# A change to a kernel

A Trainium2 kernel in raw Bass. Each change is traced through the code before it is run; then its result is given, and at the end why.

## The inputs

From the reference program:

~~~python
D_MODEL = 1024
BATCH = 1
SEQ = 512
DEPTH = 2
N_A_LAYERS = max(1, DEPTH // 2)
N_B_LAYERS = DEPTH - N_A_LAYERS
DIFF_HEADS = 8
DIFF_QK_DIM = 64
DIFF_V_DIM = 2 * DIFF_QK_DIM
T5_BUCKETS = 32
T5_MAX_DISTANCE = 128
MLA_HEADS = 16
MLA_QK_NOPE = 128
MLA_QK_ROPE = 64
MLA_V_DIM = 128
MLA_Q_LORA = 512
MLA_KV_LORA = 256
ROPE_BASE = 10000.0
D_FF = 2816
CONV_WIDTH = 3
PLE_DIM = 256
Q_BLOCK = 128
RMS_EPS = 1e-6
NEG_INF = -1e30
POS_OFFSET_MAX = 1024
DEPTH_2 = 1
HEAD_DIM = 64
NSA_HEADS = 8
NSA_KV_HEADS = 2
NSA_GROUP = NSA_HEADS // NSA_KV_HEADS
CMP_BLOCK = 32
CMP_STRIDE = 16
CMP_HIDDEN = 256
SLC_BLOCK = 64
N_SELECT = 16
WINDOW = 512
NSA_Q_BLOCK = 64
N_BRANCH = 3
CONV_CHANNELS = 256
CONV_WIDTH_2 = 31
GLA_HEADS = 4
GLA_KEY_DIM = 128
GLA_VALUE_DIM = 256
GLA_GATE_RANK = 16
GLA_TAU = 16.0
GLA_CHUNK = 64
REL_BUCKETS = 32
REL_MAX_DIST = 128
D_FF_2 = -(-8 * D_MODEL // (3 * 256)) * 256
EPS = 1e-6
NEG = -1e30
BIG = 1e30
D_IN = sum(IN_SPLITS)
def setup_inputs(seed=0):
    out = dict(first_inputs(seed))
    for name, value in second_inputs(seed + 1).items():
        if name != "x":
            out[name + "_2"] = value
    return out
def setup_inputs(seed=0):
    import zlib
    import numpy as np
    out = dict(_drawn_inputs(seed))
    spreads = {}
    factors = {'a_lam_k1': 8.0,
     'a_lam_q2': 8.0,
     'kv_norm': 4.376,
     'ckv_norm': 4.806,
     'k_nope_norm': 8.0,
     'k_pe_norm': 8.0,
     'b_cq_norm': 8.0,
     'b_q_nope_norm': 8.0,
     'b_q_pe_norm': 8.0,
     'ffn_conv_b': 3.396,
     'ple_norm': 5.78,
     'mix_norm_g_2': 2.68,
     'cmp_pos_k_2': 8.0,
     'cmp_w1_k_2': 3.303,
     'cmp_b1_k_2': 64.0,
     'cmp_w2_k_2': 3.269,
     'cmp_pos_v_2': 15.627,
     'cmp_b1_v_2': 64.0,
     'conv_b_2': 23.45,
     'conv_ln_g_2': 22.548,
     'conv_ln_b_2': 64.0,
     'gla_b_alpha_2': 8.0,
     'gla_norm_g_2': 7.083,
     'ple_norm_g_2': 200.0,
     'ffn_norm_g_2': 8.0,
     'p_2': 3.754,
     'ple_w_gate_2': 5.343,
     'ple_w_proj_2': 3.758}
    for name, (base, spread) in spreads.items():
        noise = np.random.default_rng([zlib.crc32(name.encode()), seed]).standard_normal(out[name].shape)
        drawn = base * np.exp(spread * noise) if base else spread * noise
        out[name] = jnp.asarray(drawn.astype(out[name].dtype))
    for name, factor in factors.items():
        out[name] = (out[name] * factor).astype(out[name].dtype)
    return out
~~~

## The kernel

This version passes the check below. Parts that the changes do not touch are left out, as marked.

~~~python
import math
from collections import namedtuple
from contextlib import ExitStack
import concourse.bass as bass
import numpy as np
from concourse import mybir
P = 128
S = 512
D = 1024
DC = D // P
NQ = S // P
FF = 2816
FC = FF // P
# ... lines 14 to 22 left out
CMPB, CMPS, HID = 32, 16, 256
NCMP = S // CMPS - CMPB // CMPS + 1
# ... lines 25 to 27 left out
SLOT, RING = 12 * P, 3
# ... lines 29 to 38 left out
STREAM = [
    ("a_qkv", 3 * AH, (DC, DC), (1, 1)), ("a_wo", DC, (DC, DC), (1, 1)),
    ("ffn0_in", 2 * FC, (DC, DC), (1, 1)), ("ffn0_out", 2 * DC, (FC // 2, FC // 2), (1, 1)),
    ("ple0", DC, (DC + 2, DC + 2), (2, 2)),
    ("b_dkv", 3, (DC, DC), (1, 1)), ("b_dq", 4, (DC, DC), (1, 1)), ("b_pair", 2 * B_PAIRS, (12, 8), (3, 4)),
# ... lines 44 to 46 left out
    ("c_in", 23, (DC, DC), (1, 1)), ("c_cmp", 8, (8, 8), (1, 1)), ("c_out", DC, (DC, DC), (1, 1)),
    ("ffn2_in", 2 * FC, (DC, DC), (1, 1)), ("ffn2_out", 2 * DC, (FC // 2, FC // 2), (1, 1)),
    ("ple2", DC, (DC + 2, DC + 2), (2, 2)),
]
GROUP, TILE, PER = {}, {}, {}
GROUP_END, GROUPS = [], []
_g = _t = 0
for _n, _c, _b, _per in STREAM:
    GROUP[_n], TILE[_n], PER[_n] = _g, _t, _per
    _g += _c
    for _k in range(_c):
        _t += _per[_k % 2]
        GROUP_END.append(_t)
        GROUPS.append((_n, GROUP[_n], _b))
NORM = {n: i for i, n in enumerate(
    ["attn0", "ffn0", "ple0", "attn1", "ffn1", "ple1", "mix2", "ffn2", "ple2", "final"])}
RESIDUALS = ["a_wo", "ffn0_out", "b_wo", "ffn1_out", "c_out", "ffn2_out"]
SIGNALS = """
consts_in x_in positions_in lam_in table_in p_in extra_in stage_end h_squared squares_added h_rounded h_gained h_gained2 h_summed
r_logged r_ready hi_made weights_split out_rounded out_split p_split tile_done tile_taken residual_added out_stored setup_step lam_dots lam_exps bias_built
# ... lines 67 to 77 left out
""".split()
# ... lines 79 to 119 left out
def build_program(nc, a, out):
    with ExitStack() as ctx:
# ... lines 122 to 139 left out
        slots, w_lo = sb("slots", P, RING, SLOT, rounded="w_lo")
        w_hi = nc.alloc_sbuf_tensor_at("w_hi", [P, RING, SLOT], F32R, offset=top[0]); top[0] += 4 * RING * SLOT
# ... lines 142 to 167 left out
        at = DC * S
# ... lines 169 to 204 left out
        at = DC * S
# ... lines 206 to 223 left out
        at = 0
# ... lines 225 to 246 left out
        at = c_gl
# ... lines 248 to 253 left out
        at = DC * S + 23 * S + 2 * (S + CW - 1) + 2 * S
# ... lines 255 to 265 left out
        landed = [sem(f"weights_landed_in_slot{k}") for k in range(RING)]
# ... lines 267 to 275 left out
        def ring(n):
            name, first, blocks = GROUPS[n]
            return n % RING, slice(0, blocks[(n - first) % 2] * P)
        @block.sync
        def _(sp):
# ... lines 281 to 303 left out
            for n, (name, first, blocks) in enumerate(GROUPS):
                k = n - first
                slot, at_ = ring(n)
                if n >= RING:
                    sp.wait_ge(q.tile_done, GROUP_END[n - RING])
                sp.dma_start(slots[:, slot, at_], a["w_" + name][k, :, at_]).then_inc(landed[slot], 16)
                if n == 0:
                    load_x()
                if name == "a_qkv" and k == 2:
                    a_bias_by_distance()
                if name == "c_in" and k == 2:
# ... lines 315 to 317 left out
        def _(pe):
# ... lines 319 to 321 left out
            def weights(name, k, i=0):
                n = GROUP[name] + k + i
                pe.wait_ge(q.weights_split, n + 1)
                return w_hi[:, n % RING, :], w_lo[:, n % RING, :]
            def tile(t, parity, w, first, rhs):
                wait(pe, q.tile_taken, t - 1)
                for k, (x_hi, x_lo) in enumerate(rhs):
                    hi, lo = (p_[:, (first + k) * P:(first + k + 1) * P] for p_ in w)
# ... lines 330 to 335 left out
            def first_tile(norm, name, rhs, gained=None):
                w, t = weights(name, 0), TILE[name]
                gained, n = gained or (q.h_gained, DC * NORM[norm] if norm else 0)
                wait(pe, q.tile_taken, t - 1)
                for c, (x_hi, x_lo) in enumerate(rhs):
# ... lines 341 to 346 left out
                if norm:
                    norm_sums(norm)
            def linear(name, rhs, groups, ready=None, norm=None, first=True):
# ... lines 350 to 357 left out
                if norm:
                    first_tile(norm, name, rhs[0])
                if norm or not first:
                    turn_(0, (1,))
                for i in range(1 if norm or not first else 0, groups // 2):
# ... lines 363 to 368 left out
            def ple(n):
                name = f"ple{n}"
# ... lines 371 to 386 left out
            def ffn_products(n):
                linear(f"ffn{n}_in", (gs, gs), 2 * FC, norm=f"ffn{n}")
                hidden, half = parts(f_hi, f_lo, FC), FC // 2
                linear(f"ffn{n}_out", (hidden[:half], hidden[half:]), 2 * DC,
                       [(q.f_through, FC * n + half), (q.f_through, FC * n + FC)])
            def output_products(name, n, rhs, halves):
                pe.wait_ge(q.tile_taken, TILE[name] - 1)
                first_tile(None, name, rhs[:DC], (q.out_split, n))
                linear(name, (rhs[:DC], rhs[DC:]) if halves else (rhs, rhs), (1 + halves) * DC,
                       [(q.out_split, n + len(rhs))] * 2, first=False)
            def ffn(n):
# ... lines 398 to 405 left out
            def a_step(s, par, proj, attn, tail):
                def lin_(j):
                    if isinstance(s, int) and s == 0 and j == 0:
                        first_tile("attn0", "a_qkv", gs)
                    elif proj:
                        w = weights("a_qkv", 3 * par + j, 3 * (s - par))
                        tile(TILE["a_qkv"] + 3 * s + j, (TILE["a_qkv"] + 3 * par + j) % 2, w, 0, gs)
# ... lines 413 to 423 left out
                def sums(j):
                    if proj:
# ... lines 426 to 431 left out
                if proj:
                    lin_(0)
                if tail:
                    pe.wait_ge(q.a_osquared, s - 1)
                    pe.wait_ge(q.a_logged, 2 * s if proj or attn else 2 * AH)
# ... lines 437 to 444 left out
                if proj:
                    pe.wait_ge(q.tile_taken, TILE["a_qkv"] + 3 * s + 3)
# ... lines 447 to 450 left out
                if attn:
# ... lines 452 to 457 left out
                    pe.wait_ge(q.a_vcopied, s + 1 if proj else AH)
# ... lines 459 to 466 left out
            ffn(0)
            end_stage(pe, 3)
            ple(0)
# ... lines 470 to 477 left out
            for name, n, rhs in (("b_dkv", 3, parts(b_g2_hi, b_g2_lo, DC)), ("b_dq", 4, gs)):
                for k in range(n):
                    t = TILE[name] + k
                    if t == TILE["b_dkv"]:
# ... lines 482 to 491 left out
            def b_step(s, par, proj, attn):
                cq, ck = parts(b_cq_hi, b_cq_lo, 4), parts(b_ckv_hi, b_ckv_lo, 2)
                at_ = (0, 4, 8, 0, 2, 4, 6)
                def lin_(j):
                    if proj:
                        t = TILE["b_pair"] + 7 * par + j
                        w = weights("b_pair", int(j >= 3), 2 * s)
                        tile(TILE["b_pair"] + 7 * s + j, t % 2, w, at_[j], cq if j < 3 else ck)
# ... lines 500 to 519 left out
                def product(x):
                    if attn:
# ... lines 522 to 525 left out
                        else:
                            pe.wait_ge(q.b_vcopied, 2 * s + 2 if proj else 2 * B_PAIRS)
# ... lines 528 to 532 left out
                def turn_values(x):
                    if proj:
                        pe.wait_ge(q.tile_taken, TILE["b_pair"] + 7 * s + 6 + x)
# ... lines 536 to 542 left out
                def sums(j):
                    if proj:
# ... lines 545 to 551 left out
                if proj:
# ... lines 553 to 561 left out
            ffn(1)
            end_stage(pe, 7)
            ple(1)
            end_stage(pe, 8)
            mix = parts(c_mix_hi, g_lo, DC)
            linear("c_in", (mix, mix), 23, norm="mix2")
# ... lines 568 to 577 left out
            for k in range(8):
                w = weights("c_cmp", k)
                pe.wait_ge(q.zp_made, 16)
                t = TILE["c_cmp"] + k
# ... lines 582 to 603 left out
            for kv in range(2):
                for t in range(4):
                    for i in range(NQ):
                        hd = 4 * kv + t
                        at_ = (t * NQ + i) * NCMP
                        mm = pe.matmul(scores[:, kv, at_:at_ + NCMP], c_z[64 * kv:64 * kv + 64, t, i * P:(i + 1) * P],
# ... lines 610 to 713 left out
            output_products("c_out", DC + BH, gs, 0)
            end_stage(pe, 13)
            ffn_products(2)
            end_stage(pe, 14)
            ple(2)
            end_stage(pe, 15)
            norm_sums("final")
# ... lines 721 to 734 stand in the diff
            def remainder(hi, lo, gain, c, n, signal):
                ve.wait_ge(q.h_rounded, n + c + 1)
                ve.scalar_tensor_tensor(out=lo[:, c, :], in0=h[:, c, :], scalar=vec[:, bass.ds(VEC[gain] + c, 1)],
                                        in1=hi[:, c, :].bitcast(F32), op0=ALU.mult, op1=ALU.subtract)\
                    .then_inc(signal, 1)
            def gains(name):
# ... lines 741 to 744 left out
            def add_square(norm, c):
                n = NORM[norm]
                ve.wait_ge(q.h_squared, DC * n + c + 1)
                wait(ve, q.squares_added, (DC - 1) * n + c - 1)
                ve.tensor_tensor(sq_sum, sq_sum, sq_last, ALU.add).then_inc(q.squares_added, 1)
            def chunks(step, norm, gain=None, hi=None, lo=None, signal=None, then=None):
                n = rounded[0]
                def one(i, k):
                    c = 2 * i + k
                    done = step(i, k)
                    if gain:
                        ve.wait_ge(*done)
                        rounding(hi, gain, c)
                    if not (isinstance(c, int) and c < 2):
                        add_square(norm, c - 1)
                    if lo:
                        remainder(hi, lo, gain, c, n, signal)
                    if then:
                        then(c)
                one(0, 0)
                one(0, 1)
                if norm == "mix2":
                    c_bias_rows()
                for i in range(1, DC // 2):
                    one(i, 0)
                    one(i, 1)
                rounded[0] += DC if gain else 0
            def out_lows(n, src, hi, lo, chunks):
                for k in chunks:
                    ve.wait_ge(q.out_rounded, n + k + 1)
                    ve.tensor_tensor(lo[:, k, :], src[:, k, :], hi[:, k, :].bitcast(F32), ALU.subtract)\
                        .then_inc(q.out_split, 1)
            def residual(name, norm, *gain):
                t, halves = TILE[name], name in ("ffn0_out", "ffn1_out", "ffn2_out", "b_wo")
                def add(i, k):
                    for u in range(1 + halves):
                        j = 2 * k + u if halves else k
                        at_ = t + (4 if halves else 2) * i + j
                        ve.wait_ge(q.tile_done, at_ + 1)
                        if u:
                            ve.wait_ge(q.tile_taken, at_)
# ... lines 786 to 795 stand in the diff
            def bias_of_any_positions():
                def built(ins, value):
                    ins.then_inc(q.bias_built, 1)
                    ve.wait_ge(q.bias_built, value)
                built(ve.tensor_scalar(a_tab, a_tab, AQK ** 0.5, None, ALU.mult), 1)
                built(ve.tensor_tensor(a_diff[:, AH:], a_tab[:, AH:], a_tab[:, 0:(BUCKETS - 1) * AH], ALU.subtract), 2)
                for i in range(NQ):
                    ve.tensor_scalar(a_dist[:, OFF[i]:OFF[i] + LEN[i]], posf[:, 0:LEN[i]], -1.0, posq[:, i:i + 1],
                                     ALU.mult, ALU.add).then_inc(q.bias_built, 1)
                    for hd in range(AH):
                        ve.tensor_scalar(a_bias[:, hd, OFF[i]:OFF[i] + LEN[i]], maskt[:, S - LEN[i]:S],
                                         a_tab[:, hd:hd + 1], None, ALU.add).then_inc(q.bias_built, 1)
                base = 2 + NQ * (1 + AH)
                with ve.Fori(0, BUCKETS - 1) as b:
# ... lines 810 to 813 left out
                    for hd in range(AH):
                        ve.scalar_tensor_tensor(out=a_bias[:, hd, :], in0=a_mask, scalar=a_diff[:, bass.ds(AH * b + AH + hd, 1)],
                                                in1=a_bias[:, hd, :], op0=ALU.mult, op1=ALU.add).then_inc(q.bias_built, 1)
                ve.wait_ge(q.bias_built, base + (1 + AH) * (BUCKETS - 1))
            def hidden(n, i, u, k):
                at_ = 2 * FC * n + 4 * i + 2 * u
                ve.tensor_tensor(f_c[:, k, :], f_c[:, k, :], f_sg[:, u, :], ALU.mult).then_inc(q.f_split, 1)
                ve.wait_ge(q.f_split, at_ + 1)
                ve.tensor_copy(f_hi[:, 2 * i + u, :], f_c[:, k, :]).then_inc(q.f_split, 1)
                ve.wait_ge(q.f_split, at_ + 2)
                ve.tensor_tensor(f_lo[:, 2 * i + u, :], f_c[:, k, :], f_hi[:, 2 * i + u, :].bitcast(F32), ALU.subtract)\
                    .then_inc(q.f_through, 1)
            def conv_ffn(n):
                if n == 0:
                    gains("ffn0")
                ve.wait_ge(q.r_ready, NORM[f"ffn{n}"] + 1)
                t0, f0 = TILE[f"ffn{n}_in"], 2 * FC * n
                def pair(i, u):
                    for j in range(2):
                        k = 2 * u + j
                        w = VEC[f"conv{n}"] + 4 * k + 16 * i
                        ve.wait_ge(q.tile_done, t0 + k + 1 + 4 * i)
# ... lines 836 to 842 stand in the diff
                        ve.wait_ge(q.f_conv, 2 * f0 + 2 * k + 1 + 8 * i)
                        ve.scalar_tensor_tensor(out=f_c[:, k, :], in0=f_u[:, k, 0:S], scalar=vec[:, w:w + 1],
                                                in1=f_c[:, k, :], op0=ALU.mult, op1=ALU.add).then_inc(q.f_conv, 1)
                        if j == 0 and 2 * i + u:
                            gated_(2 * i + u - 1)
                def gated_(p):
# ... lines 849 to 857 left out
                residual(f"ffn{n}_out", f"ple{n}", f"ple{n}", g_hi, g_lo, q.h_gained)
# ... lines 859 to 863 left out
            def ple(n, norm, *gain):
# ... lines 865 to 867 left out
                ve.tensor_tensor(p_lo[:, :, :], p_in_t[:, :, :], p_hi[:, :, :].bitcast(F32), ALU.subtract).then_inc(q.p_split, 1)
                ve.wait_ge(q.r_ready, NORM[f"ple{n}"] + 1)
                t0, g0 = TILE[f"ple{n}"], DC * n
                def one(i, j):
                    b = j
                    ve.wait_ge(q.tile_done, t0 + 2 * j + 1 + 4 * i)
                    ve.tensor_tensor(p_gp[:, b, :], lin[:, (t0 + 2 * j) % 2, :], r[:, :], ALU.mult)\
                        .then_inc(q.tile_taken, 1)
                    ve.wait_ge(q.tile_done, t0 + 2 * j + 2 + 4 * i)
# ... lines 877 to 883 stand in the diff
                    return q.residual_added, g0 + j + 1 + 2 * i
                chunks(one, norm, *gain)
            steps = [0]
            def did(ins):
                steps[0] += 1
                ins.then_inc(q.setup_step, 1)
# ... lines 890 to 896 stand in the diff
            ve.wait_ge(q.x_in, 16 * DC)
            for c in range(DC):
                rounding(g_hi, "attn0", c)
                if c:
# ... lines 901 to 907 stand in the diff
                did(ve.tensor_copy(posq, posq_i[:, :]))
                did(ve.tensor_tensor(a_step_ok, posf[:, 1:S], posf[:, 0:S - 1], ALU.subtract))
                did(ve.tensor_scalar(a_step_ok, a_step_ok, 1.0, None, ALU.is_equal))
                did(ve.tensor_reduce(regular[:, 0:1], a_step_ok, AX.X, ALU.min))
                did(ve.tensor_copy(regular_i[:, :], regular[:, 0:1]))
                ve.wait_ge(q.lam_in, 16)
                for x in range(2):
                    did(ve.tensor_tensor(a_lam[:, 4, :], a_lam[:, 2 * x, :], a_lam[:, 2 * x + 1, :], ALU.mult))
                    did(ve.tensor_reduce(lamd[:, x:x + 1], a_lam[:, 4, :], AX.X, ALU.add))
                ve.sem_inc(q.lam_dots, 1)
            def angles():
# ... lines 919 to 921 left out
                did(ve.tensor_scalar(k_, ang, 1 / (2 * math.pi), 12582912.0, ALU.mult, ALU.add))
                did(ve.tensor_scalar(k_, k_, 12582912.0, None, ALU.subtract))
                for part in turn_parts:
                    did(ve.scalar_tensor_tensor(out=ang, in0=k_, scalar=-part, in1=ang, op0=ALU.mult, op1=ALU.add))
                did(ve.tensor_scalar(sinb[:, :], ang, PI_IN, -PI_IN, ALU.min, ALU.max))
                did(ve.tensor_scalar(ang, ang, math.pi / 2, None, ALU.add))
                did(ve.tensor_scalar(k_, ang, math.pi, -2 * math.pi, ALU.is_gt, ALU.mult))
                did(ve.tensor_tensor(ang, ang, k_, ALU.add))
                did(ve.tensor_scalar(ang, ang, PI_IN, -PI_IN, ALU.min, ALU.max))
                ve.sem_inc(q.lam_dots, 1)
            def lam_and_bias():
                ve.wait_ge(q.lam_exps, 1)
                did(ve.tensor_tensor(nlam, lame[:, 1:2], lame[:, 0:1], ALU.subtract))
                did(ve.tensor_scalar(nlam, nlam, LAM_INIT, None, ALU.subtract))
                did(ve.tensor_scalar(asub, v1("a_sub"), 1.0 - LAM_INIT, None, ALU.mult))
                ve.wait_ge(q.g_read, 16 * NQ)
                in_a_row = ve.value_load(regular_i[0:1, 0:1])
                with ve.If(in_a_row < 1):
                    bias_of_any_positions()
            ve.wait_ge(q.r_ready, 1)
            def a_step(s, par, proj, attn, tail):
                hd = s - 1
# ... lines 944 to 950 stand in the diff
                        ve.wait_ge(q.a_scored, n + 1)
                        wait(ve, q.a_turned, n - 3)
                        bias = a_bias[:, hd, OFF[i]:OFF[i] + LEN[i]] if isinstance(hd, int) else \
                            a_bias[:, bass.ds(hd, 1), OFF[i]:OFF[i] + LEN[i]].rearrange("p a l -> p (a l)")
                        for x in range(2):
                            ve.tensor_tensor_reduce(out=a_sc[:, i, x, 0:LEN[i]], in0=scores[:, x, 0:LEN[i]], in1=bias,
                                                    scale=-(AQK ** -0.5), scalar=3e38, op0=ALU.add, op1=ALU.min,
                                                    accum_out=nmax[:, 2 * i + x:2 * i + x + 1]).then_inc(q.a_biased, 1)
                def weights_(k):
                    if attn:
                        n, i = 4 * hd + k, NQ - 1 - k
                        d = den[:, 2 * i:2 * i + 2]
                        ve.wait_ge(q.a_exped, 2 * n + 2)
                        ve.reciprocal(d, d).then_inc(q.a_recip, 1)
                        ve.wait_ge(q.a_recip, 2 * n + 1)
                        ve.tensor_tensor(d[:, 1:2], d[:, 1:2], nlam, ALU.mult).then_inc(q.a_recip, 1)
                        ve.tensor_scalar(a_sc[:, i, 0, 0:LEN[i]], a_sc[:, i, 0, 0:LEN[i]], d[:, 0:1], None, ALU.mult)\
                            .then_inc(q.a_scaled, 1)
                        ve.wait_ge(q.a_recip, 2 * n + 2)
                        ve.wait_ge(q.a_scaled, n + 1)
                        ve.scalar_tensor_tensor(out=a_sc[:, i, 0, 0:LEN[i]], in0=a_sc[:, i, 1, 0:LEN[i]],
                                                scalar=d[:, 1:2], in1=a_sc[:, i, 0, 0:LEN[i]], op0=ALU.mult,
                                                op1=ALU.add).then_inc(q.a_weights, 1)
                def normed(j):
                    if proj:
                        ve.wait_ge(q.a_factor, 2 * s + j + 1)
                        ve.scalar_tensor_tensor(out=a_qk[:, par, j, :], in0=a_raw[:, j, :],
                                                scalar=v1("a_q" if j == 0 else "a_k"), in1=a_ri[:, j, :],
                                                op0=ALU.mult, op1=ALU.mult).then_inc(q.a_normed, 1)
                biased(0)
                take_(0)
# ... lines 982 to 987 left out
                biased(1)
                weights_(0)
                take_(1)
                if isinstance(s, int) and s == 0:
                    angles()
                biased(2)
                weights_(1)
                biased(3)
                normed(0)
                weights_(2)
                weights_(3)
                normed(1)
                take_(2)
# ... lines 1001 to 1012 left out
            add_square("ple0", DC - 1)
            ple(0, "attn1", "kv", b_g2_hi, b_g2_lo, q.h_gained2)
            end_stage(ve, 4)
            add_square("attn1", DC - 1)
            gains("attn1")
            ve.wait_ge(q.r_ready, NORM["attn1"] + 1)
# ... lines 1019 to 1025 stand in the diff
                    dst = b_rt[:, 0, :] if n == 1 else b_cr[:, j, :]
                    ve.scalar_tensor_tensor(out=dst, in0=b_cr[:, j, :], scalar=v1(vname, k), in1=b_ri[:, n, :],
                                            op0=ALU.mult, op1=ALU.mult).then_inc(q.bd_normed, 1)
            for k, j in enumerate((0, 1, 3, 4, 5, 6)):
                hi = b_ckv_hi[:, k, :] if k < 2 else b_cq_hi[:, k - 2, :]
                ve.wait_ge(q.bd_normed, j + 1)
                ve.tensor_copy(hi, b_cr[:, j, :]).then_inc(q.bd_rounded, 1)
            for k, j in enumerate((0, 1, 3, 4, 5, 6)):
# ... lines 1034 to 1036 left out
                ve.tensor_tensor(lo, b_cr[:, j, :], hi.bitcast(F32), ALU.subtract)
            ve.wait_ge(q.bd_rotated, 1)
            ve.tensor_tensor(b_rt[:, 1, :], obank[:, :], sinb[:, :], ALU.mult).then_inc(q.bd_terms, 1)
            ve.tensor_tensor(b_rt[:, 2, :], b_rt[:, 0, :], cosb[:, :], ALU.mult).then_inc(q.bd_terms, 1)
            ve.wait_ge(q.bd_terms, 2)
            ve.tensor_tensor(b_kp, b_rt[:, 1, :], b_rt[:, 2, :], ALU.add).then_inc(q.bd_terms, 1)
            end_stage(ve, 5)
            def b_step(s, par, proj, attn):
                def take_(j):
                    if proj:
# ... lines 1047 to 1054 stand in the diff
                        ve.wait_ge(q.b_scored, n + 1)
                        wait(ve, q.b_turned, n - 7)
                        ve.tensor_tensor_reduce(out=b_sc[:, x, i, 0:LEN[i]], in0=scores[:, k % 2, 0:LEN[i]],
                                                in1=maskt[:, S - LEN[i]:S], scale=-((NOPE + ROPE) ** -0.5), scalar=3e38,
                                                op0=ALU.add, op1=ALU.min,
                                                accum_out=nmax[:, 4 * x + i:4 * x + i + 1]).then_inc(q.b_biased, 1)
                def weights_(x, k):
                    if attn:
                        n, i = 8 * (s - 1) + 4 * x + k, NQ - 1 - k
                        d = den[:, 4 * x + i:4 * x + i + 1]
                        ve.wait_ge(q.b_exped, n + 1)
                        ve.reciprocal(d, d).then_inc(q.b_recip, 1)
                        ve.wait_ge(q.b_recip, n + 1)
                        ve.tensor_scalar(b_sc[:, x, i, 0:LEN[i]], b_sc[:, x, i, 0:LEN[i]], d, None, ALU.mult)\
                            .then_inc(q.b_weights, 1)
                def normed(j):
                    if proj:
                        ve.wait_ge(q.b_factor, 5 * s + j + 1)
                        dst = (b_qn[:, par, 0, :], b_qn[:, par, 1, :], b_rt[:, 0, :], b_kn[:, par, 0, :],
                               b_kn[:, par, 1, :])[j]
# ... lines 1075 to 1083 stand in the diff
                        ve.tensor_copy(b_o[:, 2 * (s - 1) + x, :], obank[:, :]).then_inc(q.b_otaken, 1)
# ... lines 1085 to 1091 stand in the diff
                    ve.tensor_tensor(b_rt[:, 2, :], b_rt[:, 0, :], cosb[:, :], ALU.mult).then_inc(q.b_terms, 1)
                    ve.wait_ge(q.b_terms, 2 * s + 2)
                    ve.tensor_tensor(b_qp[:, par, :], b_rt[:, 1, :], b_rt[:, 2, :], ALU.add).then_inc(q.b_rope, 1)
                biased(1, 3); weights_(1, 2); weights_(1, 3); output(1)
            b_steps(ve, b_step)
            out_lows(DC, b_o, b_o_hi, b_o_lo, range(BH))
# ... lines 1098 to 1104 left out
            ple(1, "mix2", "mix2", c_mix_hi)
            end_stage(ve, 8)
            add_square("mix2", DC - 1)
            for c in range(DC):
                remainder(c_mix_hi, g_lo, "mix2", c, mix_n, q.h_gained)
            ve.wait_ge(q.r_ready, NORM["mix2"] + 1)
            t0 = TILE["c_in"]
# ... lines 1112 to 1118 stand in the diff
            c_take(22, 22)
            ve.memset(c_hp[:, :, 0:CW - 1], 0.0).then_inc(q.c_glu, 1)
            for x in range(2):
                ve.wait_ge(q.c_sigmoid, x + 1)
                ve.tensor_tensor(c_hp[:, x, CW - 1:], c_z[:, 12 + x, :], c_acc[:, x, :], ALU.mult)\
                    .then_inc(q.c_glu, 1)
            end_stage(ve, 9)
            for k in range(4):
                z = c_z[:, 8 + k, :].rearrange("p (n l) -> p l n", l=CMPS)
                for half in range(2):
                    rows = slice(64 * half, 64 * half + 64)
                    for over in range(2):
                        pos = vec[rows, VEC["cmp_pos"] + 16 * (k // 2) + 8 * over:VEC["cmp_pos"] + 16 * (k // 2) + 8 * over + 8]
                        ins = ve.tensor_tensor(c_zp[rows, k // 2, 8 * over:8 * over + 8, (k % 2) * NCMP:(k % 2 + 1) * NCMP],
                                               z[rows, half::2, over:over + NCMP],
                                               pos.unsqueeze(2).broadcast_to([64, 8, NCMP]), ALU.add)
                        ins.then_inc(q.zp_made, 1)
            for k in range(4):
# ... lines 1137 to 1148 stand in the diff
            ve.wait_ge(q.gl_ln, 1)
            ve.scalar_tensor_tensor(out=gl_b, in0=gl_x, scalar=0.0, in1=gl_l, op0=ALU.min, op1=ALU.subtract)\
                .then_inc(q.gl_la, 1)
            ve.wait_ge(q.gl_la, 1)
            ve.tensor_scalar(gl_l, gl_b, 1.0 / TAU, None, ALU.mult).then_inc(q.gl_la, 1)
            ve.wait_ge(q.gl_la, 2)
            ve.wait_ge(q.gl_scale, 2)
            ve.tensor_tensor_scan(gl_b, gl_reset, gl_l, 0.0, ALU.mult, ALU.add).then_inc(q.gl_scan, 1)
            ve.wait_ge(q.gl_scan, 1)
            b3 = gl_b.rearrange("p (n c) -> p n c", c=GCH)
            ve.tensor_tensor(gl_l.rearrange("p (n c) -> p n c", c=GCH), b3[:, :, GCH - 1:GCH].broadcast_to([P, NCH, GCH]),
                             b3, ALU.subtract).then_inc(q.gl_scan, 1)
# ... lines 1161 to 1163 left out
            for i in range(NQ):
                n = min(NCMP, 7 + 8 * i)
                first = S - P - P * i + CMPB - 1
                ve.tensor_copy(c_cb[:, :, i, 0:n], c_bias[:, :, first:first + CMPS * (n - 1) + 1:CMPS]).then_inc(q.cb_made, 1)
# ... lines 1168 to 1174 left out
            for kv in range(2):
                ve.wait_ge(q.cc_scored, kv + 1)
                ve.scalar_tensor_tensor(
                    out=c_cs[:, 4 * kv:4 * kv + 4, :, :].rearrange("p h i n -> p (h i n)"), in0=scores[:, kv, 0:4 * NQ * NCMP],
                    scalar=-1.0, in1=c_cb[:, 4 * kv:4 * kv + 4, :, :].rearrange("p h i n -> p (h i n)"),
                    op0=ALU.mult, op1=ALU.subtract).then_inc(q.cc_biased, 1)
# ... lines 1181 to 1184 left out
            ve.tensor_tensor(cs3, cs3, c_cmin.unsqueeze(2).broadcast_to([P, CH * NQ, NCMP]), ALU.subtract)\
                .then_inc(q.cc_reduced, 1)
            ve.wait_ge(q.cc_exped, 1)
            ve.tensor_reduce(c_cden, cs3, AX.X, ALU.add).then_inc(q.cc_reduced, 1)
# ... lines 1189 to 1200 left out
            def conv_tap(k):
                x, j = k % 2, k // 2
                if j == 0:
                    ve.wait_ge(q.c_glu, 3)
                    ve.tensor_scalar(c_acc[:, x, :], c_hp[:, x, 0:S], v1("dw", CW * x), v1("dw_b", x), ALU.mult,
                                     ALU.add).then_inc(q.conv_step, 1)
                elif j < CW:
                    ve.wait_ge(q.conv_step, k - 1)
                    ve.scalar_tensor_tensor(out=c_acc[:, x, :], in0=c_hp[:, x, j:j + S], scalar=v1("dw", CW * x + j),
                                            in1=c_acc[:, x, :], op0=ALU.mult, op1=ALU.add).then_inc(q.conv_step, 1)
# ... lines 1211 to 1213 left out
            def weights_(n):
                s, i = n // 4, NQ - 1 - n % 4
                d = den[:, 2 * i:2 * i + 2]
                ve.wait_ge(q.c_exped, 2 * n + 2)
                ve.reciprocal(d, d).then_inc(q.c_recip, 1)
                ve.wait_ge(q.c_recip, n + 1)
                ve.tensor_tensor(d, d, c_ga[:, i, 3 * s + 1:3 * s + 3], ALU.mult).then_inc(q.c_gated, 1)
                ve.wait_ge(q.c_gated, n + 1)
                for x in range(2):
                    ve.tensor_scalar(c_sc[:, i, x, 0:LEN[i]], c_sc[:, i, x, 0:LEN[i]], d[:, x:x + 1], None,
                                     ALU.mult).then_inc(q.c_weights, 1)
            for s in range(CH):
                if s in (4, 6):
                    c_output((s - 4) // 2)
                for k in range(NQ):
# ... lines 1229 to 1231 left out
                    for x in range(2):
                        ve.tensor_tensor_reduce(out=c_sc[:, i, x, 0:LEN[i]], in0=scores[:, x, 0:LEN[i]],
                                                in1=c_bias[:, s, S - LEN[i]:S], scale=-(CD ** -0.5), scalar=3e38,
                                                op0=ALU.add, op1=ALU.min,
                                                accum_out=nmax[:, 2 * i + x:2 * i + x + 1]).then_inc(q.c_biased, 1)
                    if n:
                        weights_(n - 1)
                    for j in range(2):
                        conv_tap(2 * n + j)
            weights_(4 * CH - 1)
# ... lines 1242 to 1247 left out
            for x in range(2):
                ve.scalar_tensor_tensor(out=c_acc[:, x, :], in0=stat[:, :], scalar=-1.0 / CC, in1=c_acc[:, x, :],
                                        op0=ALU.mult, op1=ALU.add).then_inc(q.ln_cent, 1)
# ... lines 1251 to 1278 left out
            for n in range(1, NCH):
                ve.wait_ge(q.gl_state, n)
                ve.scalar_tensor_tensor(out=gl_st[:, n, :], in0=gl_st[:, n - 1, :], scalar=gl_dn[:, n - 1:n],
                                        in1=gl_us[:, n - 1, :], op0=ALU.mult, op1=ALU.add).then_inc(q.gl_state, 1)
# ... lines 1283 to 1289 left out
            for x in range(2):
                for odd in range(2):
# ... lines 1292 to 1294 left out
                    ve.tensor_tensor(o4, b[:, 0:NCH // 2 * GCH].rearrange("p (n c) -> p n c", c=GCH), o4, ALU.add)\
# ... lines 1296 to 1305 left out
            residual("c_out", "ffn2")
            end_stage(ve, 13)
            add_square("ffn2", DC - 1)
            gains("ffn2")
            ve.wait_ge(q.r_ready, NORM["ffn2"] + 1)
            t0 = TILE["ffn2_in"]
            def gated(i, u):
# ... lines 1313 to 1323 stand in the diff
            for i in range(0, FC // 2):
                gated(i, 0)
                gated(i, 1)
            residual("ffn2_out", "ple2", "ple2", g_hi, g_lo, q.h_gained)
            end_stage(ve, 14)
            add_square("ple2", DC - 1)
            ple(2, "final")
# ... lines 1331 to 1337 left out
        def _(ac):
            def high_half(n):
                slot, at_ = ring(n)
                ac.wait_ge(landed[slot], 16 * (n // RING + 1))
                ac.activation(w_hi[:, slot, at_], slots[:, slot, at_], ACT.Copy).then_inc(q.hi_made, 1)
            def before(n):
                if n + RING - 1 < len(GROUPS):
                    high_half(n + RING - 1)
            def out_highs(src, hi, chunks):
                for k in chunks:
                    ac.activation(hi[:, k, :], src[:, k, :], ACT.Copy).then_inc(q.out_rounded, 1)
            def square(norm, c, sem_, value):
                n = NORM[norm]
# ... lines 1351 to 1357 left out
            def residual_squares(name, norm, stage):
                per = 2 if name in ("ffn0_out", "ffn1_out", "ffn2_out", "b_wo") else 1
                t = TILE[name] + per
                for c in range(DC):
                    for u in range(per):
                        before(GROUP[name] + per * c + u)
                    if c < DC - 1:
                        square(norm, c, q.tile_taken, t + per * c)
                end_stage(ac, stage)
                square(norm, DC - 1, q.tile_taken, t + per * (DC - 1))
# ... lines 1368 to 1378 left out
            def conv_ffn(n):
                factor(f"ffn{n}")
                t0, f0 = TILE[f"ffn{n}_in"], 2 * FC * n
                def pair(i, u):
                    for j in range(2):
                        k = 2 * u + j
                        w = VEC[f"conv{n}"] + 4 * k + 16 * i
                        before(GROUP[f"ffn{n}_in"] + k + 4 * i)
# ... lines 1387 to 1400 left out
            def ple(n, norm, stage):
                factor(f"ple{n}")
                t0, g0 = TILE[f"ple{n}"], DC * n
                def sigmoid(i, j):
                    before(GROUP[f"ple{n}"] + j + 2 * i)
# ... lines 1406 to 1409 left out
                square(norm, 0, q.residual_added, g0 + 1)
                for i in range(1, DC // 2):
                    for j in range(2):
                        sigmoid(i, j)
                        square(norm, 2 * i + j - 1, q.residual_added, g0 + 2 * i + j)
                end_stage(ac, stage)
                square(norm, DC - 1, q.residual_added, g0 + DC)
# ... lines 1417 to 1427 left out
            for n in range(RING - 1):
# ... lines 1429 to 1434 left out
            def a_step(s, par, proj, attn, tail):
                hd = s - 1
                def squared(j):
                    if proj:
                        ac.wait_ge(q.tile_taken, TILE["a_qkv"] + 3 * s + j + 1)
# ... lines 1440 to 1448 left out
                def factor_(j):
                    if proj:
# ... lines 1451 to 1455 left out
                if proj:
                    before(GROUP["a_qkv"] + 3 * s)
# ... lines 1458 to 1461 left out
                if proj:
                    before(GROUP["a_qkv"] + 3 * s + 1)
# ... lines 1464 to 1468 left out
                if proj:
                    before(GROUP["a_qkv"] + 3 * s + 2)
# ... lines 1471 to 1497 left out
            ple(0, "attn1", 4)
# ... lines 1499 to 1501 left out
            for j in range(7):
                before(GROUP["b_dkv"] + j)
                ac.wait_ge(q.tile_taken, TILE["b_dkv"] + j + 1)
# ... lines 1505 to 1509 left out
            def b_step(s, par, proj, attn):
                def squared(j):
                    if proj:
                        ac.wait_ge(q.tile_taken, TILE["b_pair"] + 7 * s + j + 1)
                        ac.activation(b_sq[:, j, :], b_raw[:, j, :], ACT.Square).then_inc(q.b_squared, 1)
                def exps(x, k):
                    if attn:
# ... lines 1517 to 1521 left out
                        first = 2 * (4 * x + k)
                        if not proj and first < BH - 2:
                            ac.wait_ge(q.b_otaken, first + 2)
                            out_highs(b_o, b_o_hi, (first, first + 1))
                def factor_(j):
                    if proj:
# ... lines 1528 to 1539 left out
                def split(u):
                    if proj:
                        before(GROUP["b_pair"] + 2 * s + u)
                def values(x):
                    if proj:
                        ac.wait_ge(q.b_vturned, 2 * s + x + 1)
                        ac.activation(b_v[:, par, x, :], obank[:, :], ACT.Copy).then_inc(q.b_vcopied, 1)
                squared(0); exps(0, 0); squared(1); exps(0, 1); squared(2); split(0); factor_(0); exps(0, 2); squared(3)
                factor_(1); exps(0, 3); squared(4); factor_(2); exps(1, 0); turned(0, 0, 1); factor_(3)
                exps(1, 1); turned(0, 2, 3); factor_(4); split(1); exps(1, 2); exps(1, 3)
# ... lines 1550 to 1559 left out
            ple(1, "mix2", 8)
            load_p(2)
            factor("mix2")
            for j in range(23):
                before(GROUP["c_in"] + j)
                if j in (14, 15):
                    ac.wait_ge(q.tile_taken, TILE["c_in"] + j + 1)
                    ac.activation(c_acc[:, j - 14, :], c_z[:, j, :], ACT.Sigmoid).then_inc(q.c_sigmoid, 1)
                if j in (20, 21):
                    ac.wait_ge(q.tile_taken, TILE["c_in"] + j + 1)
# ... lines 1570 to 1586 left out
            for k in range(4):
                before(GROUP["c_cmp"] + 2 * k)
                before(GROUP["c_cmp"] + 2 * k + 1)
                ac.wait_ge(q.tile_taken, TILE["c_cmp"] + 2 * k + 2)
# ... lines 1591 to 1643 left out
            residual_squares("c_out", "ffn2", 13)
            factor("ffn2")
            t0 = TILE["ffn2_in"]
            def gate(i, u):
                before(GROUP["ffn2_in"] + 2 * u + 4 * i)
# ... lines 1649 to 1651 left out
                before(GROUP["ffn2_in"] + 2 * u + 1 + 4 * i)
# ... lines 1653 to 1656 left out
            ple(2, "final", 15)
            factor("final")
            for c in range(DC):
                ac.wait_ge(q.residual_added, 3 * DC + c + 1)
                ac.dma_start(out[c * P:(c + 1) * P, :], g[:, c, :]).then_inc(q.out_stored, 16)
        @block.gpsimd
# ... lines 1663 to 1673 stand in the diff
def _side_by_side(tiles):
    return tiles.transpose(1, 0, 2).reshape(P, -1)
def _halves(tiles):
    n, _, k = tiles.shape
    return tiles.reshape(n, P, 2, k // 2).transpose(0, 2, 1, 3).reshape(2 * n, P, k // 2)
def _columns(v):
# ... lines 1680 to 1694 left out
def _lay_out(x):
# ... lines 1696 to 1712 left out
    def ffn_in(first, second):
        return np.stack([_blocks(first), _blocks(second)], axis=1).reshape(2 * FC, P, D)
    def ple(gate, proj):
        return np.concatenate([_blocks(gate), _blocks(proj)], axis=2)
    for n in range(2):
        w = f["ffn_w_in"][n]
        a[f"w_ffn{n}_in"] = ffn_in(w[:, :FF], w[:, FF:])
        a[f"w_ffn{n}_out"] = _halves(_blocks(f["ffn_w_out"][n]))
        a[f"w_ple{n}"] = ple(f["ple_w_gate"][n], f["ple_w_proj"][n])
    a["w_ffn2_in"] = ffn_in(f["ffn_w_gate_2"][0], f["ffn_w_up_2"][0])
    a["w_ffn2_out"] = _halves(_blocks(f["ffn_w_down_2"][0]))
    a["w_ple2"] = ple(f["ple_w_gate_2"][0], f["ple_w_proj_2"][0])
# ... lines 1725 to 1738 left out
    nq, kc, vc, ks, vs, kw, vw, ng, cu, gq, gk, gv, ga, gr = np.split(w, np.cumsum(splits)[:-1], axis=1)
# ... lines 1740 to 1790 left out
~~~

## The check

Each version is built for the chip and then run in the instruction-level simulator with its race detector on. The run must end, and the outputs must be finite and agree with the reference within bounds. A version can fail by a data race, a semaphore race, a deadlock, NaN or inf, wrong values, a read of memory that it has not written, or a refusal by the build. The simulator fills memory that was never written with NaN and refuses most reads of bytes that still belong to an earlier tile.

## Change 1, to the kernel above

~~~diff
--- before.py
+++ after.py
@@ -721,14 +721,6 @@
         @block.vector
         def _(ve):
             rounded = [0]
-            def low_half(n):
-                slot, at_ = ring(n)
-                ve.wait_ge(q.hi_made, n + 1)
-                ve.tensor_tensor(w_lo[:, slot, at_], slots[:, slot, at_], w_hi[:, slot, at_].bitcast(F32), ALU.subtract)\
-                    .then_inc(q.weights_split, 1)
-            def after(n):
-                if n + RING - 1 < len(GROUPS):
-                    low_half(n + RING - 1)
             def rounding(hi, gain, c):
                 ve.tensor_scalar(hi[:, c, :], h[:, c, :], vec[:, bass.ds(VEC[gain] + c, 1)], None, ALU.mult)\
                     .then_inc(q.h_rounded, 1)
@@ -786,10 +778,7 @@
                         ve.tensor_tensor(h[:, 2 * i + k, :], lin[:, (t + j) % 2, :], h[:, 2 * i + k, :], ALU.add)\
                             .then_inc(q.tile_taken, 1)
                     return q.tile_taken, at_ + 1
-                def next_halves(c):
-                    for u in range(1 + halves):
-                        after(GROUP[name] + (1 + halves) * c + u)
-                chunks(add, norm, *gain, then=next_halves)
+                chunks(add, norm, *gain)
             def take(t, par, dst):
                 ve.wait_ge(q.tile_done, t + 1)
                 ve.tensor_tensor(dst, lin[:, par, :], r[:, :], ALU.mult).then_inc(q.tile_taken, 1)
@@ -836,7 +825,6 @@
                         wait(ve, q.f_first, f0 + 4 * i + k - 3)
                         ve.tensor_tensor(f_u[:, k, 2:S + 2], lin[:, (t0 + k) % 2, :], r[:, :], ALU.mult)\
                             .then_inc(q.tile_taken, 1)
-                        after(GROUP[f"ffn{n}_in"] + k + 4 * i)
                         ve.wait_ge(q.f_first, f0 + k + 1 + 4 * i)
                         ve.scalar_tensor_tensor(out=f_c[:, k, :], in0=f_u[:, k, 1:S + 1], scalar=vec[:, w + 1:w + 2],
                                                 in1=f_c[:, k, :], op0=ALU.mult, op1=ALU.add).then_inc(q.f_conv, 1)
@@ -877,7 +865,6 @@
                     ve.wait_ge(q.ple_sigmoid, g0 + j + 1 + 2 * i)
                     ve.tensor_tensor(p_t[:, b, :], lin[:, (t0 + 2 * j + 1) % 2, :], p_sg[:, b, :], ALU.mult)\
                         .then_inc(q.tile_taken, 1)
-                    after(GROUP[f"ple{n}"] + j + 2 * i)
                     ve.wait_ge(q.tile_taken, t0 + 2 * j + 2 + 4 * i)
                     ve.tensor_tensor(h[:, 2 * i + j, :], h[:, 2 * i + j, :], p_t[:, b, :], ALU.add)\
                         .then_inc(q.residual_added, 1)
@@ -890,7 +877,6 @@
                 ve.wait_ge(q.setup_step, steps[0])
             did(ve.memset(a_rows[:, S:], NEG))
             did(ve.memset(eps[:, :], EPS))
-            low_half(0)
             ve.wait_ge(q.g_made, 1)
             ve.tensor_scalar(a_rows[:, 0:S], scores[0:AH, 0, :], AQK ** 0.5, None, ALU.mult).then_inc(q.g_rowed, 1)
             ve.wait_ge(q.consts_in, 32)
@@ -901,7 +887,6 @@
                     add_square("attn0", c)
                 remainder(g_hi, g_lo, "attn0", c, 0, q.h_gained)
             rounded[0] += DC
-            low_half(1)
             def regularity_and_lam():
                 ve.wait_ge(q.positions_in, 16 * (NQ + 2))
                 did(ve.tensor_copy(posf, pos_i))
@@ -944,7 +929,6 @@
                 def take_(j):
                     if proj:
                         take(TILE["a_qkv"] + 3 * s + j, (TILE["a_qkv"] + 3 * par + j) % 2, a_raw[:, j, :])
-                        after(GROUP["a_qkv"] + 3 * s + j)
                 def biased(k):
                     if attn:
                         n, i = 4 * hd + k, NQ - 1 - k
@@ -1019,7 +1003,6 @@
             t0 = TILE["b_dkv"]
             for j in range(7):
                 take(t0 + j, (t0 + j) % 2, b_cr[:, j, :])
-                after(GROUP["b_dkv"] + j)
             for n, (tiles, vname) in enumerate((((0, 1), "ckv"), ((2,), "k_pe"), ((3, 4, 5, 6), "cq"))):
                 ve.wait_ge(q.bd_factor, n + 1)
                 for k, j in enumerate(tiles):
@@ -1047,8 +1030,6 @@
                         ve.wait_ge(q.tile_done, TILE["b_pair"] + 7 * s + j + 1)
                         ve.tensor_copy(b_raw[:, j, :], lin[:, (TILE["b_pair"] + 7 * par + j) % 2, :])\
                             .then_inc(q.tile_taken, 1)
-                        if j == 2:
-                            after(GROUP["b_pair"] + 2 * s)
                 def biased(x, k):
                     if attn:
                         n, i = 8 * (s - 1) + 4 * x + k, NQ - 1 - k
@@ -1075,9 +1056,6 @@
                         vname = ("q_nope", "q_nope", "q_pe", "k_nope", "k_nope")[j]
                         ve.scalar_tensor_tensor(out=dst, in0=b_raw[:, j, :], scalar=v1(vname), in1=b_ri[:, j, :],
                                                 op0=ALU.mult, op1=ALU.mult).then_inc(q.b_normed, 1)
-                def split():
-                    if proj:
-                        after(GROUP["b_pair"] + 2 * s + 1)
                 def output(x):
                     if attn:
                         ve.wait_ge(q.b_pv, 2 * s - 1 + x)
@@ -1085,7 +1063,7 @@
                 take_(0); biased(0, 0); take_(1); biased(0, 1); weights_(0, 0); take_(2); biased(0, 2)
                 weights_(0, 1); normed(0); take_(3); biased(0, 3); weights_(0, 2); normed(1); take_(4)
                 biased(1, 0); weights_(0, 3); normed(2); take_(5); biased(1, 1); weights_(1, 0); normed(3)
-                take_(6); biased(1, 2); weights_(1, 1); normed(4); split(); output(0)
+                take_(6); biased(1, 2); weights_(1, 1); normed(4); output(0)
                 if proj:
                     ve.wait_ge(q.b_rotated, s + 1)
                     ve.tensor_tensor(b_rt[:, 1, :], obank[:, :], sinb[:, :], ALU.mult).then_inc(q.b_terms, 1)
@@ -1112,7 +1090,6 @@
             def c_take(j, jj):
                 ve.wait_ge(q.tile_done, t0 + j + 1)
                 ve.tensor_tensor(c_z[:, j, :], lin[:, (t0 + jj) % 2, :], r[:, :], ALU.mult).then_inc(q.tile_taken, 1)
-                after(GROUP["c_in"] + j)
             for i in range(0, 11):
                 for u in range(2):
                     c_take(2 * i + u, u)
@@ -1137,12 +1114,10 @@
                 t = TILE["c_cmp"] + 2 * k
                 ve.wait_ge(q.tile_done, t + 1)
                 ve.tensor_copy(c_hid[:, k, :], lin[:, t % 2, 0:2 * NCMP]).then_inc(q.tile_taken, 1)
-                after(GROUP["c_cmp"] + 2 * k)
                 ve.wait_ge(q.tile_done, t + 2)
                 ve.wait_ge(q.tile_taken, t + 1)
                 ve.tensor_tensor(c_hid[:, k, :], lin[:, (t + 1) % 2, 0:2 * NCMP], c_hid[:, k, :], ALU.add)\
                     .then_inc(q.tile_taken, 1)
-                after(GROUP["c_cmp"] + 2 * k + 1)
             ve.memset(gl_reset, 1.0).then_inc(q.gl_scale, 1)
             ve.wait_ge(q.gl_scale, 1)
             ve.memset(gl_reset.rearrange("p (n c) -> p n c", c=GCH)[:, :, 0:1], 0.0).then_inc(q.gl_scale, 1)
@@ -1313,11 +1288,9 @@
                 ve.wait_ge(q.tile_done, t0 + 2 * u + 1 + 4 * i)
                 ve.tensor_tensor(f_c[:, 2 * u, :], lin[:, (t0 + 2 * u) % 2, :], r[:, :], ALU.mult)\
                     .then_inc(q.tile_taken, 1)
-                after(GROUP["ffn2_in"] + 2 * u + 4 * i)
                 ve.wait_ge(q.tile_done, t0 + 2 * u + 2 + 4 * i)
                 ve.tensor_tensor(f_c[:, 2 * u + 1, :], lin[:, (t0 + 2 * u + 1) % 2, :], r[:, :], ALU.mult)\
                     .then_inc(q.tile_taken, 1)
-                after(GROUP["ffn2_in"] + 2 * u + 1 + 4 * i)
                 ve.wait_ge(q.tile_taken, t0 + 2 * u + 2 + 4 * i)
                 ve.wait_ge(q.s_gate, u + 1 + 2 * i)
                 hidden(2, i, u, 2 * u + 1)
@@ -1663,11 +1636,18 @@
         def _(po):
             def causal_within_chunks():
                 po.wait_ge(q.gl_attc, GH)
+                po.wait_ge(q.weights_split, GROUP["c_out"] + 2)
                 for odd in range(2):
                     half = gl_am[64 * odd:64 * odd + 64, :, :, :].rearrange("p h n c -> p (h n) c")
                     po.affine_select(out=half, in_=half, compare_op=ALU.is_ge, fill=0.0, base=0,
                                      pattern=[[0, GH * NCH // 2], [1, GCH]], channel_multiplier=-1).then_inc(q.gl_mask, 1)
-            causal_within_chunks()
+            for n, (name, first, blocks) in enumerate(GROUPS):
+                if n == GROUP["c_out"] + 2:
+                    causal_within_chunks()
+                slot, at_ = ring(n)
+                po.wait_ge(q.hi_made, n + 1)
+                po.tensor_tensor(w_lo[:, slot, at_], slots[:, slot, at_], w_hi[:, slot, at_].bitcast(F32),
+                                 ALU.subtract).then_inc(q.weights_split, 1)
 def _blocks(w):
     k, m = w.shape
     return w.reshape(k // P, P, m // P, P).transpose(2, 1, 0, 3).reshape(m // P, P, k)
~~~

### Trace

1. The hunks, in order.
   - `low_half` and `after` leave the vector stream (`slots`, `w_hi`, `w_lo`, `hi_made`, `weights_split`).
   - `residual` loses `next_halves`. `conv_ffn`, `ple`, `a_step.take_`, the `b_dkv` loop, `b_step` (after tile 2, and `split`), `c_take`, the `c_cmp` loop and the `ffn2` gating lose their `after` calls.
   - Setup loses `low_half(0)` and `low_half(1)`.
   - gpsimd gets one loop over all `GROUPS`: wait `hi_made`, subtract into `w_lo`, increment `weights_split`.
   - `causal_within_chunks` moves to just before group `GROUP["c_out"] + 2` and gains a wait on `weights_split`.

2. Is the new instruction legal? It is `po.tensor_tensor(w_lo[...], slots[...], w_hi[...].bitcast(F32), ALU.subtract)`. `slots` comes from `sb`, and `w_hi` from `alloc_sbuf_tensor_at`, so all are SBUF; GpSimd is barred only from PSUM. The largest block is 12*128 = 1536 columns on 128 partitions, and each core handles its own 16 partitions. The expression and dtypes are those of the removed vector form. The Trainium skill names `TENSOR_TENSOR` on GPSIMD (GPSIMD Engine Reference) and says the elementwise path computes in fp32. It does not say how that engine writes the rounded format. No space changes.

3. Are the bytes ready and free? Group 0: sync fills slot 0, ACT waits `landed[0]` 16 and raises `hi_made` to 1, and gpsimd waits for 1. Group 3 reuses slot 0. Sync waits `q.tile_done, GROUP_END[0]`; PE's group-0 products follow `pe.wait_ge(q.weights_split, 1)`, which follows gpsimd's completion. The DMA of group 3 is therefore after gpsimd's reads and writes and after PE's reads. ACT's rewrite of `w_hi` slot 0 waits `landed` 32, so it is behind the same chain. If `w_lo` is a view of `slots`, as `rounded="w_lo"` suggests, the subtraction is in place and ACT's read precedes it through `hi_made`. For the last group N-1, the same waits hold with N in place of 1. The ring closes.

4. Can `weights_split` be met by different increments? Every increment now sits in gpsimd's single loop, in order of n. Each Q7 core is strict FIFO and an instruction completes only when all eight cores are done, so a count of n+1 means groups 0 to n are split. No vector increment remains in the printed lines; all `after` and `low_half` uses are gone. Closed by the loop itself.

5. Does the core-to-core warning bite? Split n+1 reads another slot, and split n+3 is behind the DMA chain of step 3. The subtraction maps each partition to itself. Both `affine_select`s act in place on disjoint halves of `gl_am`. No instruction reads partitions that a different core has just written.

6. Does the mask deadlock? Before n = c_out+2, gpsimd has issued splits 0 to c_out+1, which raise the count to exactly `GROUP["c_out"] + 2`. The added wait can be met provided those splits get their high halves. `before(GROUP["c_cmp"] + 7)` makes the high half of c_out+1; its load needs `tile_done` of c_cmp group 6 only. No mask is needed there. `gl_attc` belongs to the gated-attention work between c_cmp and c_out, which needs no c_out+2 weights. PE first needs group c_out+2 inside the output products, after the mask. The `gl_attc` increment lies in left-out lines, but its old wait is unchanged and its consumers come before `output_products("c_out", ...)`. No cycle is found.

7. Can the rest of the stream deadlock? ACT creates high halves in order 0, 1, then n+2 in `before(n)`; gpsimd consumes in the same order. Group n+2 needs `tile_done` of n-1, whose high half came in `before(n-3)`. The vector engine has fewer waits than before, so this adds no cycle.

8. Previously a PE wait on `weights_split` also proved vector progress. Is that proof still given? In `a_step`, the split for group n followed the taking of group n-2. `tile` has `wait(pe, q.tile_taken, t - 1)`: tile 5 waits for 4 takes, meaning tiles 0 to 3, so group 3's take is proved. The increment stood directly before the removed `after`, so the same vector prefix is covered. For middle trips the arithmetic is identical. For `ple`, with two tiles per group, the t-1 wait covers all of group n-2 too.

9. `b_step` is different: `split()` stood after `normed(4)`. It made group 2s+3, used by tile 7(s+1)+3. That tile waits for `take_(1)` of step s+1, and the vector stream places that after `normed(4)` of s. For s = 0, tile 10 waits for 9 takes, including tile 8. Covered.

10. `residual` placed its splits after the remainder of chunk c, where there is one, and the square sum of chunk c-1. Does PE lose anything? Next-stage reads use `h_gained`, `out_split`, `f_through` or, in `ple`, `p_split`. PSUM reuse for chunk c+1 waits for `tile_taken`. The PE wait lines inside the `b_dkv` and `c_cmp` product loops and `norm_sums` are left out, so they cannot be confirmed.

11. The vector engine also loses knowledge of ACT through `hi_made`. In `conv_ffn`, at i=1, k=0, the rewrite of `f_u[:, 0]` waits f0+1, ACT's first use of that buffer. In `ple`, the rewrite of `p_gp` follows the earlier `ple_sigmoid` wait. `a_raw` and `b_raw` columns 0 and 1 (0 to 4 for b) are behind `a_factor` and `b_factor`; the value columns are behind PE's in-order turns. ffn2's `f_c` is behind `s_gate`. Rewriting `nmax` is behind `a_exped` or `b_exped`. Across stages `end_stage` stands. After `c_cmp`, `gl_reset` is written with no ACT wait left before it; what its bytes overlap is in left-out lines, and nothing printed shows a clash.

12. Did a removed block separate a same-engine read-after-write? The VectorE page says the DRAIN does not make one safe. `ple` keeps `ve.wait_ge(q.tile_taken, t0 + 2 * j + 2 + 4 * i)`. `conv_ffn` keeps the `f_first` wait before reading `f_u`. `c_cmp` keeps `tile_taken, t + 1`. ffn2 keeps `tile_taken` and `s_gate`. Setup uses `setup_step` waits, and `remainder` keeps `h_rounded`. The removed wait was on ACT's count. Nothing opens.

13. Values: the same operands, one fp32 subtraction, the same destination. GpSimd being slower changes time only, because PE waits for each split.

14. Weighing. No fault follows from the printed lines. The riskiest new access is gpsimd's write of `w_lo` in a reused slot; it is closed by `sp.wait_ge(q.tile_done, GROUP_END[n - RING])` together with PE's `weights_split` wait. The leftover risk is a hidden ordering that leaned on the old vector position, most likely around `c_cmp` and `gl_reset`, and would show as a data race. The forecast is a pass.

Verdict before the run: it passes the check (chance of passing: 80 in 100).

### Result

The version passed the check. It also gave the right result on a Trainium2 chip.

## Why change 1 passed

A near version failed with a data race:

~~~text
RaceCondition: Serialization hazard (Pool instruction with Q7 core 4 reading SBUF partitions 64-79 then Pool instruction with Q7 core 0 reading SBUF partitions 64-79): the earlier instruction is Pool instruction #245 and engine Pool is only synchronized with Pool instructions through #243 when the current instruction issues; two Q7 cores both reading, or both writing, the same 16 SBUF partitions at the same time can corrupt data and hang the Pool engine (seen on trn2 hardware). Make the Pool engine wait for the earlier instruction's completion before it issues the current one.
Earlier instruction:
[cut]
~~~

From that version to this one:

~~~diff
--- before.py
+++ after.py
@@ -1637,4 +1637,5 @@
             def causal_within_chunks():
                 po.wait_ge(q.gl_attc, GH)
+                po.wait_ge(q.weights_split, GROUP["c_out"] + 2)
                 for odd in range(2):
                     half = gl_am[64 * odd:64 * odd + 64, :, :, :].rearrange("p h n c -> p (h n) c")
~~~

The risky place is the join between the weight splits and `causal_within_chunks`. A split such as `w_lo[:, slot, at_]` starts at partition 0, so core 4 serves partitions 64-79. The `affine_select` on `gl_am[64 * odd:64 * odd + 64, ...]` with `odd` = 1 starts at partition 64, so core 0 serves 64-79. The deciding rule is the message's: two Pool instructions must not have different Q7 cores both reading, or both writing, the same 16 partitions unless Pool waits for the first to complete. The GPSIMD page adds that consecutive Pool instructions are not a barrier between cores.

The near version had only `po.wait_ge(q.gl_attc, GH)` there. By the message, Pool was then synchronized with its own instructions through #243, but not with the later #245. Its message names core 4 then core 0 on 64-79, with #245 not waited for. The earlier one must be a split, because, of the printed Pool instructions, only a split has operands that start at partition 0 and span 128 partitions, which puts core 4 on 64-79; which split #245 is, likely the last before the mask, is inferred. The later one is the upper-half select. The line `po.wait_ge(q.weights_split, GROUP["c_out"] + 2)` requires splits 0 to c_out+1, every one issued by then, and differs alone between the versions.

The two selects start at 0 and 64 and use disjoint halves. Going back from the upper half to split c_out+2, the printed wait is `po.wait_ge(q.hi_made, n + 1)`. ACT makes that high half in `before(GROUP["c_out"])`, likely after work that depends on the mask; those lines are left out. In the kernel before the change, the mask was the only printed Pool compute work.

The trace in hindsight. The forecast was right. Steps 3 and 4 carry the ring and count arguments, and they hold.

Step 5 is false: "No instruction reads partitions that a different core has just written". The upper select's core 0 reads and writes partitions 64-79, which core 4 has just read and written for a split. The added wait makes this safe.

Step 6 counts the added wait correctly but tests it only for deadlock. Step 14 ranks slot reuse as riskiest and misses the core handover.

The pass settles, in the simulator, the doubts of steps 10 and 11 about left-out waits and `gl_reset`, and step 2's doubt about the GpSimd write. The chip run gave right values too. Steps 6, 10 and 11 rested partly on left-out lines.

To carry over. When work moves to GpSimd beside Pool instructions whose operands start at another partition, map the Q7 cores from each start partition and require a completion wait wherever two cores meet the same 16 partitions, in both directions.
